# Rescheduling of the second norm2/Strassen operand pass and of the weight hi/lo splitting around the pre-units, with the second-half residual loads moved to another tile tag

A Trainium2 kernel in Tile, reviewed for correctness before it was run.

## The reference

~~~python
import jax, jax.numpy as jnp
from jax import lax
import numpy as np
D_MODEL = 1024
BATCH = 1
SEQ = 128
DEPTH = 1
DEC_BATCH = 1
DEC_SEQ = 1024
PAST_LEN = 128
GRID_W = 64
D_RNN = 1024
N_LRU_HEADS = 4
LRU_HEAD_DIM = D_RNN // N_LRU_HEADS
LRU_C = 8.0
CONV_W = 4
CONV_LEFT = 2
CONV_RIGHT = 1
D_FNET = 512
N_FNET_GROUPS = 8
FNET_GROUP_DIM = D_FNET // N_FNET_GROUPS
N_IN = 2 * D_RNN + D_FNET + 2 * D_MODEL
D_FF = ((8 * D_MODEL + 3 * 256 - 1) // (3 * 256)) * 256
EPS = 1e-6
kernel_name = "hybrid_rglru_fnet_diffusion_step"
def rmsnorm(x, g):
    xf = x.astype(jnp.float32)
    y = xf * lax.rsqrt(jnp.mean(xf * xf, axis=-1, keepdims=True) + EPS)
    return (y * g.astype(jnp.float32)).astype(x.dtype)
def adaln_params(c_silu, ada_w, ada_b):
    mod = c_silu @ ada_w + ada_b
    return [m[:, None, :] for m in jnp.split(mod, 6, axis=-1)]
def depthwise_conv(x, w, b):
    L = x.shape[1]
    xp = jnp.pad(x, ((0, 0), (CONV_LEFT, CONV_RIGHT), (0, 0)))
    y = b
    for k in range(CONV_W):
        y = y + xp[:, k:k + L, :] * w[k]
    return y
def _lin_combine(e1, e2):
    a1, b1 = e1
    a2, b2 = e2
    return a1 * a2, a2 * b1 + b2
def rglru_direction(x, wa, ba, wx, bx, lam, h0, reverse):
    B, L, _ = x.shape
    xh = x.reshape(B, L, N_LRU_HEADS, LRU_HEAD_DIM)
    r = jax.nn.sigmoid(jnp.einsum('blhd,hde->blhe', xh, wa).reshape(B, L, D_RNN) + ba)
    i = jax.nn.sigmoid(jnp.einsum('blhd,hde->blhe', xh, wx).reshape(B, L, D_RNN) + bx)
    log_a = -LRU_C * r * jax.nn.softplus(-lam)
    a = jnp.exp(log_a)
    mult = jnp.sqrt(-jnp.expm1(2.0 * log_a))
    b = mult * (i * x)
    if reverse:
        b = b.at[:, -1].add(a[:, -1] * h0)
    else:
        b = b.at[:, 0].add(a[:, 0] * h0)
    _, h = lax.associative_scan(_lin_combine, (a, b), axis=1, reverse=reverse)
    return h
def rglru_bidir(x, wa, ba, wx, bx, lam, h0_f, h0_b):
    xf = x.astype(jnp.float32)
    h_f = rglru_direction(xf, wa[0].astype(jnp.float32), ba[0].astype(jnp.float32), wx[0].astype(jnp.float32),
                          bx[0].astype(jnp.float32), lam[0].astype(jnp.float32), h0_f.astype(jnp.float32), False)
    h_b = rglru_direction(xf, wa[1].astype(jnp.float32), ba[1].astype(jnp.float32), wx[1].astype(jnp.float32),
                          bx[1].astype(jnp.float32), lam[1].astype(jnp.float32), h0_b.astype(jnp.float32), True)
    out = (h_f + h_b).astype(x.dtype)
    return out, h_f[:, -1].astype(x.dtype), h_b[:, 0].astype(x.dtype)
def fourier_mix(xf, on_grid):
    B, L, _ = xf.shape
    xg = xf.astype(jnp.float32).reshape(B, L, N_FNET_GROUPS, FNET_GROUP_DIM)
    if on_grid:
        rows = L // GRID_W
        xg = xg.reshape(B, rows, GRID_W, N_FNET_GROUPS, FNET_GROUP_DIM)
        f = jnp.fft.fftn(xg, axes=(1, 2, 4), norm="ortho").real
    else:
        f = jnp.fft.fftn(xg, axes=(1, 3), norm="ortho").real
    return f.reshape(B, L, D_FNET).astype(xf.dtype)
def block(x, mod, h0_f, h0_b, on_grid, norm1_g, norm2_g, w_in, b_in, conv_w, conv_b, lru_wa, lru_ba, lru_wx,
          lru_bx, lru_lambda, w_lru_out, w_fnet_out, w_out, ffn_w_in, ffn_w_out):
    shift1, scale1, gate1, shift2, scale2, gate2 = mod
    h = rmsnorm(x, norm1_g) * (1.0 + scale1) + shift1
    z = h @ w_in + b_in
    x_r = z[..., :D_RNN]
    y_r = z[..., D_RNN:2 * D_RNN]
    x_f = z[..., 2 * D_RNN:2 * D_RNN + D_FNET]
    g = jax.nn.sigmoid(z[..., 2 * D_RNN + D_FNET:])
    g_a = g[..., :D_MODEL]
    g_b = g[..., D_MODEL:]
    x_r = depthwise_conv(x_r, conv_w, conv_b)
    rec, hf_last, hb_first = rglru_bidir(x_r, lru_wa, lru_ba, lru_wx, lru_bx, lru_lambda, h0_f, h0_b)
    out_a = (rec * jax.nn.gelu(y_r)) @ w_lru_out
    out_b = fourier_mix(x_f, on_grid) @ w_fnet_out
    mixed = (g_a * out_a + g_b * out_b) @ w_out
    x = x + gate1 * mixed
    h2 = rmsnorm(x, norm2_g) * (1.0 + scale2) + shift2
    uv = h2 @ ffn_w_in
    u = uv[..., :D_FF]
    v = uv[..., D_FF:]
    x = x + gate2 * ((jax.nn.silu(u) * v) @ ffn_w_out)
    return x, hf_last, hb_first
def setup_inputs(seed: int = 0) -> dict:
    key = jax.random.key(seed)
    ks = jax.random.split(key, 26)
    f32 = jnp.float32
    nrm = lambda k, s, sc: jax.random.normal(k, s, f32) * sc
    u = jax.random.uniform(ks[15], (DEPTH, 2, D_RNN), f32, minval=0.9, maxval=0.999)
    a0 = u ** (1.0 / LRU_C)
    lru_lambda = jnp.log(a0) - jnp.log1p(-a0)
    return {
        "x_prompt": nrm(ks[0], (BATCH, SEQ, D_MODEL), 1.0),
        "x_sample": nrm(ks[1], (DEC_BATCH, DEC_SEQ, D_MODEL), 1.0),
        "state_lru": nrm(ks[2], (DEC_BATCH, DEPTH, 2, D_RNN), 0.5),
        "c": nrm(ks[3], (DEC_BATCH, D_MODEL), 1.0),
        "c_ctx": nrm(ks[4], (D_MODEL,), 1.0),
        "norm1_g": 1.0 + nrm(ks[5], (DEPTH, D_MODEL), 0.02),
        "norm2_g": 1.0 + nrm(ks[6], (DEPTH, D_MODEL), 0.02),
        "ada_w": nrm(ks[7], (DEPTH, D_MODEL, 6 * D_MODEL), 0.02),
        "ada_b": nrm(ks[8], (DEPTH, 6 * D_MODEL), 0.02),
        "w_in": nrm(ks[9], (DEPTH, D_MODEL, N_IN), D_MODEL ** -0.5),
        "b_in": nrm(ks[10], (DEPTH, N_IN), 0.02),
        "conv_w": nrm(ks[11], (DEPTH, CONV_W, D_RNN), CONV_W ** -0.5),
        "conv_b": nrm(ks[12], (DEPTH, D_RNN), 0.02),
        "lru_wa": nrm(ks[13], (DEPTH, 2, N_LRU_HEADS, LRU_HEAD_DIM, LRU_HEAD_DIM), LRU_HEAD_DIM ** -0.5),
        "lru_ba": nrm(ks[14], (DEPTH, 2, D_RNN), 0.02),
        "lru_wx": nrm(ks[16], (DEPTH, 2, N_LRU_HEADS, LRU_HEAD_DIM, LRU_HEAD_DIM), LRU_HEAD_DIM ** -0.5),
        "lru_bx": nrm(ks[17], (DEPTH, 2, D_RNN), 0.02),
        "lru_lambda": lru_lambda,
        "w_lru_out": nrm(ks[18], (DEPTH, D_RNN, D_MODEL), D_RNN ** -0.5),
        "w_fnet_out": nrm(ks[19], (DEPTH, D_FNET, D_MODEL), D_FNET ** -0.5),
        "w_out": nrm(ks[20], (DEPTH, D_MODEL, D_MODEL), D_MODEL ** -0.5),
        "ffn_w_in": nrm(ks[21], (DEPTH, D_MODEL, 2 * D_FF), D_MODEL ** -0.5),
        "ffn_w_out": nrm(ks[22], (DEPTH, D_FF, D_MODEL), D_FF ** -0.5),
        "final_g": 1.0 + nrm(ks[23], (D_MODEL,), 0.02),
    }
def reference(x_prompt, x_sample, state_lru, c, c_ctx, norm1_g, norm2_g, ada_w, ada_b, w_in, b_in, conv_w, conv_b,
              lru_wa, lru_ba, lru_wx, lru_bx, lru_lambda, w_lru_out, w_fnet_out, w_out, ffn_w_in, ffn_w_out,
              final_g):
    xp = x_prompt
    xs = x_sample
    B = x_prompt.shape[0]
    zeros = jnp.zeros((B, D_RNN), x_prompt.dtype)
    c_ctx_silu = jax.nn.silu(c_ctx)[None, :]
    c_silu = jax.nn.silu(c)
    layer_states = []
    for l in range(DEPTH):
        lp = (norm1_g[l], norm2_g[l], w_in[l], b_in[l], conv_w[l], conv_b[l], lru_wa[l], lru_ba[l], lru_wx[l],
              lru_bx[l], lru_lambda[l], w_lru_out[l], w_fnet_out[l], w_out[l], ffn_w_in[l], ffn_w_out[l])
        mod_ctx = adaln_params(c_ctx_silu, ada_w[l], ada_b[l])
        mod_lat = adaln_params(c_silu, ada_w[l], ada_b[l])
        xp, hf_last, hb_first = block(xp, mod_ctx, zeros, zeros, False, *lp)
        layer_states.append(jnp.stack([hf_last, hb_first], axis=1))
        xs, _, _ = block(xs, mod_lat, state_lru[:, l, 0], state_lru[:, l, 1], True, *lp)
    new_state_lru = jnp.stack(layer_states, axis=1)
    y_prompt = rmsnorm(xp, final_g)
    y_sample = rmsnorm(xs, final_g)
    return (y_prompt, y_sample, new_state_lru)
_drawn_inputs = setup_inputs
def setup_inputs(seed=0):
    import zlib
    import numpy as np
    out = dict(_drawn_inputs(seed))
    spreads = {}
    factors = {'norm1_g': 4.608, 'norm2_g': 7.801, 'lru_ba': 8.0, 'lru_bx': 7.469, 'final_g': 2.907}
    for name, (base, spread) in spreads.items():
        noise = np.random.default_rng([zlib.crc32(name.encode()), seed]).standard_normal(out[name].shape)
        drawn = base * np.exp(spread * noise) if base else spread * noise
        out[name] = __import__('jax').numpy.asarray(drawn.astype(out[name].dtype))
    for name, factor in factors.items():
        out[name] = (out[name] * factor).astype(out[name].dtype)
    return out
~~~

## The kernel before

This version passed the check below.

Parts that the change does not touch are left out, as marked.

~~~python
import math
import sys
from contextlib import ExitStack
import numpy as np
import concourse.bass as bass
import concourse.tile as tile
from concourse import mybir
from concourse._compat import with_exitstack
F32 = mybir.dt.float32
F32R = mybir.dt.float32r
AF = mybir.ActivationFunctionType
ALU = mybir.AluOpType
PSUM = bass.MemoryType.PSUM
DRAM = bass.MemoryType.DRAM
P = 128
D = 1024
KD = D // P
LAT = 1024
CTX = 128
T = LAT + CTX
CH = T // 3
H = T // 2
HC = H // 2
NPRE = 7
NW = 33
NC = 34
C2 = 2 * NC
NF = 8 * NW + NC
FF = 2816
NJ = FF // P
GRPS = [[0, 1]] + [list(range(s, s + 4)) for s in range(2, NJ, 4)]
EPS = 1e-6
NT = 33
MARGIN = 2.0
_VECS = [("n1g", 8), ("n2g", 8), ("fg", 8), ("b_in", 36), ("cw", 32), ("cb", 8), ("ba", 16), ("bx", 16),
         ("lam", 16), ("st", 16), ("ada_b", 48), ("c", 16)]
VOFF, NV = {}, 0
# ... lines 38 to 42 left out
class Step:
    def __init__(self, t, pe, post=None, pieces=(), pre=None, before=None, quiet=False):
        self.t, self.pe, self.post, self.pieces, self.pre, self.before = t, pe, post, list(pieces), pre, before
        self.quiet, self.after, self.first = quiet, None, False
        self.cap = 3 - max(1, len(self.pieces))
@with_exitstack
def kernel_body(ctx: ExitStack, tc: tile.TileContext, xT, vecs, cbc, bfb, ada1, ada2, w_in, w_xf, gatew,
# ... lines 50 to 52 left out
    cst = ctx.enter_context(tc.tile_pool(name="cst", bufs=1))
    lp = ctx.enter_context(tc.tile_pool(name="lp", bufs=4))
    tp = ctx.enter_context(tc.tile_pool(name="tp", bufs=NT))
    sm = ctx.enter_context(tc.tile_pool(name="sm", bufs=2))
    psa = ctx.enter_context(tc.tile_pool(name="psa", bufs=2, space=PSUM))
    dr = ctx.enter_context(tc.tile_pool(name="dr", bufs=1, space=DRAM))
    pools, open_pools = {}, {}
    def open_pool(key, *defs, **kw):
        for g in reversed(open_pools.pop(key, [])):
            g.__exit__(None, None, None)
        gs = [tc.tile_pool(name=n, bufs=b, reuse_waits="tile", **kw) for n, b in defs]
# ... lines 64 to 80 left out
    def TT(name, dt=F32, shape=(P, T)):
        t = tp.tile(list(shape), dt, name=name, tag="T")
        held.append(t)
        return t
    def LL(name, shape=(P, T)):
        return lp.tile(list(shape), F32, name=name, tag="L")
    def Z(name="z"):
        return pools["psz"].tile([P, 3, 512], F32, name=name, tag="z")
    def G(name="g"):
        return pools["psg"].tile([P, 2, 512], F32, name=name, tag="g")
    def A(name="a"):
        return psa.tile([P, 512], F32, name=name, tag="a")
    gelu_d = dr.tile([KD, P, T], F32, name="gelu_d")
    p_d = dr.tile([KD, P, T], F32, name="p_d")
    sga_d = dr.tile([KD, P, T], F32, name="sga_d")
    sgb_d = dr.tile([KD, P, T], F32, name="sgb_d")
    x2_d = dr.tile([KD, P, T], F32, name="x2_d")
    s_d = dr.tile([NJ, P, T], F32, name="s_d")
    vec = cst.tile([P, NV], F32, name="vec")
    nc_s.dma_start(vec[:], vecs)
    ident = cst.tile([P, P], F32, name="ident")
# ... lines 102 to 118 left out
    ones = cst.tile([P, P], F32, name="ones")
    nc_v.memset(ones, 1.0)
    omean = cst.tile([P, 2], F32, name="omean")
    nc_v.memset(omean, 1.0 / D)
    epst = cst.tile([P, 1], F32, name="epst")
    nc_v.memset(epst, EPS)
    stt = cst.tile([P, 16], F32, name="stt")
    s1 = cst.tile([P, 2, 8], F32, name="s1")
    b1 = cst.tile([P, 2, 8], F32, name="b1")
    mods = cst.tile([P, 4, 2, 8], F32, name="mods")
    s2 = cst.tile([P, 2, 8], F32, name="s2")
    spn = cst.tile([P, 16], F32, name="spn")
    spp = cst.tile([P, 16], F32, name="spp")
    csil = cst.tile([P, 16], F32, name="csil")
    nc_a.activation(csil, V("c", 0, 16), AF.Silu)
    csil3 = csil[:].rearrange("p (k v) -> p k v", v=2)
    c4 = cst.tile([P, 8, 4], F32R, name="c4")
    nc_v.tensor_copy(c4[:, :, 0:2], csil3)
    nc_v.tensor_sub(c4[:, :, 2:4], csil3, c4[:, :, 0:2].bitcast(F32))
    b4 = cst.tile([P, 8, 4], F32R, name="b4")
    sel = cst.tile([4, 2], F32, name="sel")
    bz = cst.tile([P, 4, 2], F32, name="bz")
# ... lines 141 to 146 left out
    def raw_tile():
        return pools["wraw"].tile([P, 1024], F32, name="wr", tag="wr")
# ... lines 149 to 157 left out
    def piece_prep(i):
# ... lines 159 to 162 left out
        h = pools["whl"].tile([P, 2, 1024], F32R, name="hl", tag="hl")
# ... lines 164 to 182 left out
    def weave():
        for f in woven.pop(0) if woven else ():
            f()
    def mm3(ps, hl, wk, ks, xhi, xlo, first, last):
        for k in ks:
            weave()
# ... lines 189 to 191 left out
            for i, (w, xx) in enumerate(passes):
                for c in range(3):
                    nc_t.matmul(ps[:, c, :CH], w, xx[:, c * CH:(c + 1) * CH],
                                start=(k == first and i == 0), stop=(k == last and i == 2))
    def split(src, hi, lo, eng=None):
        (eng or nc_v.tensor_copy)(hi, src)
        nc_v.tensor_sub(lo, src, hi.bitcast(F32))
# ... lines 199 to 209 left out
    def stat_rsqrt(st, n):
        r = sm.tile([P, 18], F32, name="r", tag="r")
        nc_a.activation(r[:, :2 * n], st[:, :2 * n], AF.Sqrt, bias=epst[:])
        rr = sm.tile([P, 18], F32, name="rr", tag="rr")
# ... lines 214 to 217 left out
    def stat_bcast(rr, dst, skip=None):
        for t, o in enumerate(dst):
            dg = sm.tile([P, P], F32, name="dg", tag="dg", bufs=3)
# ... lines 221 to 476 left out
    F = {}
# ... lines 478 to 520 left out
    def dft_a(ct):
        c0 = (ct % 2) * P
        def part(q):
            X = fx["X", ct // 2]
# ... lines 525 to 538 left out
        def ctx_part():
            X = fx["X", ct // 2]
# ... lines 541 to 644 left out
    lbox = {}
    def load_l(key, src, new=None):
        t = (new or LL)("ld")
        nc_s.dma_start(t[:], src)
        lbox[key] = t
    ob_op = {}
    def ob_item(m):
# ... lines 652 to 655 left out
        def prep():
            if m % 2 == 0:
                ob_op[m // 2] = pools["whl"].tile([P, 2, 1024], F32R, name="hl", tag="hl")
            h, r = ob_op[m // 2], box.pop("r")
            s = LL("fe", (P, 512))
            nc_v.tensor_add(s[:, 0:256], r[:, 0:256], r[:, 256:512])
            nc_v.tensor_sub(s[:, 256:512], r[:, 512:768], r[:, 768:1024])
            o = slice((m % 2) * 512, (m % 2) * 512 + 512)
            nc_a.copy(h[:, 0, o], s)
            nc_v.tensor_sub(h[:, 1, o], s, h[:, 0, o].bitcast(F32))
            cost["A"] += 0.6
# ... lines 667 to 669 left out
    def ob_steps(m):
        box = {}
        def part(odd, hl):
            w = ob_op[m // 2]
            ps = box["ps"]
            for k in range(2):
                for i, (we, x_) in enumerate(((0, fhi), (0, flo), (1, fhi))):
                    o = (m % 2) * 512 + odd * 256 + k * P
                    for c in range(2):
                        nc_t.matmul(ps[:, c, :NF], w[:, we, o:o + P], x_[2 * k + odd][:, c, :],
                                    start=(not odd and k == 0 and i == 0), stop=(odd == 1 and k == 1 and i == 2),
                                    skip_group_check=odd == 1)
        def pe_e(hl):
            box["ps"] = G()
            part(0, hl)
            for c in range(2):
                nc_t.matmul(box["ps"][:, c, :NF], nyq["w"][:72, m * P:(m + 1) * P], nyq["x"][:72, c, :], start=False,
                            stop=True)
        def post_e():
            box["e"] = TT("eb", shape=(P, 2, NF))
            nc_a.copy(box["e"], box["ps"][:, :2, :NF])
            cost["A"] += 0.8
        def pe_o(hl):
# ... lines 693 to 699 left out
        def post_o():
            g = TT("gbob")
            sb = lbox.pop(("sgb", m))
            ps, eb = box["ps"], box["e"]
            n = LAT + C2
            rows = ps[:, :2, :8 * NW].rearrange("p h (r w) -> p h r w", w=NW)
            er = eb[:, :, :8 * NW].rearrange("p h (r w) -> p h r w", w=NW)
            nc_a.copy(g[:, :LAT].rearrange("p (h r w) -> p h r w", h=2, w=64)[:, :, :, 0:NW], rows)
            nc_a.copy(g[:, LAT:n].rearrange("p (h n) -> p h n", h=2), ps[:, :2, 8 * NW:NF])
            g3 = g[:, :LAT].rearrange("p (r w) -> p r w", w=64)
            for h, r0, r1, to in ((0, 1, 8, slice(15, 8, -1)), (1, 0, 8, slice(8, 0, -1)), (0, 0, 1, slice(0, 1))):
# ... lines 711 to 728 left out
    def p_tasks():
# ... lines 730 to 733 left out
        def g(k):
# ... lines 735 to 737 left out
            plo[k] = TT(f"plo{k}", F32R)
            split(lbox.pop(("p", k)), phi[k], plo[k], nc_a.copy)
        return [((lambda: (f(0), f(1))), 0, 0)] + [((lambda k=k: g(k)), 1.2, 1.4) for k in range(KD)]
    mx = [[None] * KD, [None] * KD]
    def oa_post(ps, m):
        s = lbox.pop(("sga", m))
        q = lbox.pop(("gbob", m))
        nc_v.tensor_mul(v3(s[:]), ps[:, :, :CH], v3(s[:]))
        nc_v.tensor_add(s, s, q)
        for h in range(2):
            sc = s[:, h * H:(h + 1) * H]
            t = mx[h][m] = TT("mx", F32R, (P, 2, H))
            nc_a.copy(t[:, 0], sc)
            nc_v.tensor_sub(t[:, 1], sc, t[:, 0].bitcast(F32))
        cost["D"] += 4.2
        cost["A"] += 1.4
    x2 = [None] * KD
    acc2 = {}
    def resid(dst, ps, gq, m, src, lo, hi):
        e = min(hi, LAT)
        nc_v.scalar_tensor_tensor(dst[:, lo:e], ps[:, :e - lo], mods[:, gq, 0, m:m + 1], src[:, lo:e],
                                  op0=ALU.mult, op1=ALU.add)
        if e < hi:
            nc_v.scalar_tensor_tensor(dst[:, e:hi], ps[:, e - lo:hi - lo], mods[:, gq, 1, m:m + 1], src[:, e:hi],
                                      op0=ALU.mult, op1=ALU.add)
    def resid2(dst, ps, gq, m, src):
        nc_v.scalar_tensor_tensor(dst[:, :768].rearrange("p (c n) -> p c n", c=2), ps[:, 0:2, :CH],
                                  mods[:, gq, 0, m:m + 1], src[:, :768].rearrange("p (c n) -> p c n", c=2),
                                  op0=ALU.mult, op1=ALU.add)
    def accum_sq(m, lo, hi, add, new=None):
        if lo not in acc2:
            if "a" not in acc2:
                acc2["a"] = LL("acc2")
            acc2[lo] = True
            nc_a.activation(acc2["a"][:, lo:hi], x2[m][:, lo:hi], AF.Square)
        else:
            s = (new or LL)("sq2", shape=(P, hi - lo))
            nc_a.activation(s, x2[m][:, lo:hi], AF.Square)
            add(acc2["a"][:, lo:hi], acc2["a"][:, lo:hi], s)
    def mm_half(ps, w, ks, xs, first=True, last=True):
        for i, k in enumerate(ks):
            weave()
            xhi, xlo = xs(k)
            for j, (e, xx) in enumerate(((0, xhi), (0, xlo), (1, xhi))):
                for c in range(2):
                    nc_t.matmul(ps[:, c, :HC], w(e, k), xx[:, c * HC:(c + 1) * HC],
                                start=(first and i == 0 and j == 0), stop=(last and i == len(ks) - 1 and j == 2), skip_group_check=not first)
    def two(ap):
        return ap.rearrange("p (c n) -> p c n", c=2)
    def wo_step(m, half):
        box = {}
        lo = half * H
        def pe(hl):
            if half == 0:
                w = hl[0]
                if m >= 5:
                    lbox["wo", m] = w
            else:
                w = lbox.pop(("wo", m)) if m >= 5 else hl[0]
            ps = box["ps"] = G()
            mm_half(ps, lambda e, k: w[:, e, k * P:(k + 1) * P], range(KD), lambda k: (mx[half][k][:, 0], mx[half][k][:, 1]))
            if half and m == 3:
                scope_w(1)
                advance(state["prep"] + 4, state["prep"])
            if m == (4 if half else KD - 1):
                mx[half][:] = [None] * KD
        def post():
            src = lbox.pop(("x", m, half))
            ps = box["ps"]
            if half == 0:
                x2[m] = TT(f"x2_{m}")
                nc_v.scalar_tensor_tensor(two(x2[m][:, :H]), ps[:, :, :HC], mods[:, 0, 0, m:m + 1], two(src[:, :H]),
                                          op0=ALU.mult, op1=ALU.add)
            else:
                e = LAT - H - HC
                for v, c, a, n in ((0, 0, 0, HC), (0, 1, 0, e), (1, 1, e, HC - e)):
                    o = c * HC + a
                    nc_v.scalar_tensor_tensor(x2[m][:, H + o:H + o + n], ps[:, c, a:a + n], mods[:, 0, v, m:m + 1],
                                              src[:, o:o + n], op0=ALU.mult, op1=ALU.add)
            nc_p.dma_start(x2_d[m][:, lo:lo + H], x2[m][:, lo:lo + H])
            accum_sq(m, lo, lo + H, nc_v.tensor_add)
            cost["D"] += 1.7
            cost["A"] += 0.8
        def pre():
            t = LL("ld", (P, H))
            nc_s.dma_start(t[:], xT[m][:, lo:lo + H])
            lbox["x", m, half] = t
        return Step(6.4, pe, post, [] if half and m >= 5 else [w_out[m]], pre=pre)
    bop, b22, thi, tlo, top = [None] * KD, [None] * 4, [None] * 4, [None] * 4, [None] * KD
    nb = {}
    spans2 = (((0, H),), ((H, LAT), (LAT, T)))
    def norm2_sum(half):
        st = stat_mean(acc2["a"], *spans2[half])
        if half:
            acc2.clear()
        nb["rr"] = stat_rsqrt(st, 5)
    def norm2_bcast(half):
        if half == 0:
            z = G("bc")
            flat = z[:].rearrange("p c n -> p (c n)")
            nb["bc"] = [flat]
        else:
            nb["bc"] = [A("bc")[:], A("bc")[:]]
        dst, skip = [], []
        for s, o in zip(spans2[half], nb["bc"]):
            for _, c, a, n in token_tiles(*s):
                dst.append(o[:, a - s[0]:a - s[0] + n])
                skip.append(c)
        stat_bcast(nb["rr"], dst, skip)
    def norm2_scale(k, half):
        for v, (s, bc) in enumerate(zip(spans2[half], nb["bc"])):
            o = x2[k][:, s[0]:s[1]]
            nc_v.scalar_tensor_tensor(o, o, s2[:, v, k:k + 1], bc[:, :s[1] - s[0]], op0=ALU.mult, op1=ALU.mult)
    def norm2_shift(k, half):
        for v, s in enumerate(spans2[half]):
            o = x2[k][:, s[0]:s[1]]
            nc_a.activation(o, o, AF.Identity, bias=mods[:, 1, v, k:k + 1])
    def norm2_tasks0():
        def f(k):
            if k == 0:
                norm2_scale(0, 0)
            t = bop[k] = TT("b1", F32R, (P, 2, H))
            o = x2[k][:, :H]
            nc_a.activation(t[:, 0], o, AF.Identity, bias=mods[:, 1, 0, k:k + 1])
            if k + 1 < KD:
                norm2_scale(k + 1, 0)
            nc_v.scalar_tensor_tensor(t[:, 1], o, mods[:, 1, 0, k:k + 1], t[:, 0].bitcast(F32), op0=ALU.add,
                                      op1=ALU.subtract)
            norm2_shift(k, 0)
        return [((lambda k=k: f(k)), 1.6, 1.6) for k in range(KD)]
    def norm2_tasks1():
        def scale(q):
            for k in (q, q + 4):
                norm2_scale(k, 1)
                norm2_shift(k, 1)
            t = b22[q] = TT("b22", F32R, (P, 2, H))
            nc_a.copy(t[:, 0], x2[q + 4][:, H:])
        def t2(q):
            b12, b2, t = x2[q][:, H:], x2[q + 4][:, H:], b22[q]
            nc_v.tensor_sub(x2[q][:, :H], b12, x2[q][:, :H])
            nc_v.tensor_sub(b12, b2, b12)
            nc_v.tensor_sub(t[:, 1], b2, t[:, 0].bitcast(F32))
            nc_v.tensor_sub(b2, b2, x2[q][:, :H])
            top[q + 4] = TT("t2", F32R, (P, 2, H))
            nc_a.copy(top[q + 4][:, 0], b2)
        def t2_lo(q):
            nc_v.tensor_sub(top[q + 4][:, 1], x2[q + 4][:, H:], top[q + 4][:, 0].bitcast(F32))
        def t13(q):
            thi[q], tlo[q] = [TT(n, F32R, (P, 2, H)) for n in ("thi", "tlo")]
            split(two(x2[q][:]), thi[q], tlo[q][:], nc_a.copy)
            x2[q] = None
        def t4(q):
            o = x2[q + 4][:, :H]
            nc_v.tensor_sub(o, o, x2[q + 4][:, H:])
            top[q] = TT("t4", F32R, (P, 2, H))
            split(o, top[q][:, 0], top[q][:, 1], nc_a.copy)
            x2[q + 4] = None
        seq = [(scale, 0), (scale, 1), (t2, 0), (scale, 2), (t2_lo, 0), (t2, 1), (scale, 3), (t2_lo, 1), (t2, 2),
               (t2_lo, 2), (t2, 3), (t2_lo, 3)] + [(t13, q) for q in range(4)] + [(t4, q) for q in range(4)]
        us = {scale: 1.8, t2: 3.0, t2_lo: 0.75, t13: 1.35, t4: 1.5}
        return [((lambda f=f, q=q: f(q)), 0.0, us[f]) for f, q in seq]
    def x_of(name):
        def f(k):
            if name == "B11":
                return bop[k][:, 0], bop[k][:, 1]
            if name == "B21":
                return bop[k + 4][:, 0], bop[k + 4][:, 1]
            if name == "B22":
                return b22[k][:, 0], b22[k][:, 1]
            if name in ("T2", "T4"):
                t = top[k + 4 if name == "T2" else k]
                return t[:, 0], t[:, 1]
            c = name == "T3"
            return thi[k][:, c], tlo[k][:, c]
        return f
    shi, slo = {}, {}
    fbox = {}
    class Unit:
        pass
    unit_of = {}
    def unit_items(j, rest):
        un = unit_of[j]
        ho = lambda: pools["who"].tile([P, 2, 512], F32R, name="ho", tag="ho")
        def load(both):
            un.a1 = raw_tile()
            nc_s.dma_start(un.a1[:], w_uv[j])
            if both:
                un.a2 = raw_tile()
                nc_s.dma_start(un.a2[:], w_uv[NJ + j])
        def parts(src):
            h = ho()
            nc_a.copy(h[:, 0], src)
            nc_v.tensor_sub(h[:, 1], src, h[:, 0].bitcast(F32))
            cost["A"] += 0.6
            cost["D"] += 0.7
            return h
        def s2_():
            un.x = LL("sx", (P, 1024))
            nc_v.tensor_add(un.x[:, 0:512], un.a2[:, 0:512], un.a2[:, 512:])
            nc_v.tensor_sub(un.x[:, 512:], un.a1[:, 0:512], un.a2[:, 0:512])
            nc_v.tensor_sub(un.a2[:, 0:512], un.x[:, 0:512], un.a1[:, 0:512])
            cost["D"] += 2.1
            return parts(un.a2[:, 0:512])
        def s4_():
            nc_v.tensor_sub(un.a1[:, 512:], un.a1[:, 512:], un.a2[:, 0:512])
            h = parts(un.a1[:, 512:])
            un.a1 = un.a2 = un.x = None
            cost["D"] += 0.7
            return h
        def a12_():
            h = parts(un.a1[:, 512:])
            if rest is None:
                un.a1 = None
            return h
        no = lambda: None
        head = [Item(lambda: load(rest is not None), lambda: parts(un.a1[:, 0:512]), 1)]
        a12 = [Item(no, a12_, 1)]
        if rest is None:
            return head + a12
        s2 = [Item((lambda: load(True)) if rest else no, s2_, 1)]
        tail = [Item(no, lambda: parts(un.x[:, 512:]), 1), Item(no, lambda: parts(un.x[:, 0:512]), 1),
                Item(no, lambda: parts(un.a2[:, 512:]), 1), Item(no, s4_, 1)]
        return s2 + tail if rest else head + s2 + a12 + tail
    def unit_steps(j, rest=None, W=None):
        un = unit_of.setdefault(j, Unit())
        items = unit_items(j, rest)
        sps = {}
        def product(name, grp, x, first):
            def pe(hl):
                if first:
                    setattr(un, grp, G())
                w = hl[0]
                mm_half(getattr(un, grp), lambda e, k: w[:, e, k * P:(k + 1) * P], range(4), x_of(x), first)
            return pe
        def ps(grp):
            return getattr(un, grp)[:, :, :HC]
        def e1():
            un.w1 = W()
            nc_a.copy(two(un.w1[:, 0:H]), ps("al"))
            cost["A"] += 0.7
        def e2():
            nc_a.activation(two(un.w1[:, H:T]), ps("al"), AF.Silu)
            un.al = None
            cost["A"] += 0.8
        def e6():
            nc_v.tensor_add(two(un.w1[:, 0:H]), ps("be"), two(un.w1[:, 0:H]))
            un.be = None
            cost["D"] += 0.75
        def e7():
            un.w2 = TT("w2") if j < 3 else LL("w2")
            nc_v.tensor_add(two(un.w2[:, 0:H]), ps("ga"), two(un.w1[:, 0:H]))
            cost["D"] += 0.75
        def e5():
            nc_v.tensor_add(two(un.w2[:, H:T]), ps("de"), two(un.w2[:, 0:H]))
            cost["D"] += 0.75
        def e4():
            nc_v.tensor_add(two(un.w2[:, 0:H]), ps("ga"), two(un.w1[:, 0:H]))
            un.ga = None
            nc_v.tensor_mul(un.w1[:, H:T], un.w1[:, H:T], un.w2[:, 0:H])
            nc_p.dma_start(s_d[j][:, 0:H], un.w1[:, H:T])
            cost["D"] += 1.5
        def e3():
            nc_v.tensor_add(two(un.w1[:, 0:H]), ps("de"), two(un.w1[:, 0:H]))
            un.de = None
            nc_a.activation(un.w1[:, 0:H], un.w1[:, 0:H], AF.Silu)
# ... lines 1003 to 1006 left out
            cost["A"] += 0.8
        todo = {"P1": ("al", "B11", True, e1), "P6": ("be", "T2", True, e6), "P2": ("al", "B21", False, e2),
                "P7": ("ga", "T3", True, e7), "P5": ("de", "T1", True, e5), "P4": ("ga", "T4", False, e4),
                "P3": ("de", "B22", False, e3)}
        order = ["P1", "P2"] if rest is None else ["P6", "P7", "P5", "P4", "P3"] if rest else list(todo)
        for n, item in zip(order, items):
            grp, x, first, post = todo[n]
            st = Step(3.2, product(n, grp, x, first), post, [item])
            st.cap = 3
            sps[n] = st
        return sps
    def s_load(j):
        t = LL("sld")
        nc_s.dma_start(t[:], s_d[j])
        fbox["u", j] = t
    def s_split(j):
        shi[j] = TT("shi", F32R)
        slo[j] = TT("slo", F32R)
        split(fbox.pop(("u", j)), shi[j], slo[j], nc_a.copy)
        cost["D"] += 1.3
        cost["A"] += 1.3
    def fo_step(gi, m):
# ... lines 1029 to 1038 left out
        def post():
            resid2(x2[m], box["ps"], 3, m, x2[m])
            resid(x2[m], box["ps"][:, 2, :], 3, m, x2[m], 768, T)
            cost["D"] += 1.6
            nxt = GRPS[gi + 1]
            if m % 2 == 0 and m // 2 < len(nxt):
                s_load(nxt[m // 2])
            if m % 2 == 1 and m // 2 < len(nxt):
                s_split(nxt[m // 2])
            if m == KD - 1:
                for j in js:
                    del shi[j], slo[j]
        def pre():
            if gi == 0:
                x2[m] = TT(f"x2_{m}")
                nc_s.dma_start(x2[m][:], x2_d[m])
        return Step(1.47 * n, pe, post, [w_ff[gi - 1, m // 2] if n == 4 else w_ff2[m // 4]] if m % per == 0 else [],
                    pre=pre)
    SPANS = ((640, T), (0, CH), (CH, 640))
    def last_step(si, ms):
# ... lines 1059 to 1061 left out
        def pe(hl):
            if hl:
# ... lines 1064 to 1066 left out
                wh, wl = TT("wh", F32R, (P, 1024)), TT("wl", F32R, (P, 1024))
                split(r, wh, wl, nc_a.copy)
                fbox["w"].append((wh, wl))
            ps = Z()
            box["ps"] = ps
# ... lines 1072 to 1074 left out
            for j, b, m in order:
                if si == 2 and ms[0] == 3 and j == js[0] and m == ms[1]:
                    nb["rr"] = stat_sum(acc2["a"], *SPANS[1])
                w = fbox["w"][m // 2]
                o = (m % 2) * 4 + j - js[0]
                whi, wlo = w[0][:, o * P:(o + 1) * P], w[1][:, o * P:(o + 1) * P]
                for i, (ww, xx) in enumerate(((whi, shi[j]), (whi, slo[j]), (wlo, shi[j]))):
                    nc_t.matmul(ps[:, b, :hi - lo], ww, xx[:, lo:hi], start=(j == js[0] and i == 0),
                                stop=(j == js[-1] and i == 2))
        def post():
            for b, m in enumerate(ms):
                resid(x2[m], box["ps"][:, b, :], 3, m, x2[m], lo, hi)
            for m in ms:
                accum_sq(m, lo, hi, nc_v.tensor_add if (si == 2 and m > 5) or (si == 1 and m > 5) else nc_p.tensor_add, TT)
        return Step(0.0, pe, post, [w_ff[len(GRPS) - 2, q] for q in range(3)] if si == 0 and ms[0] == 0 else [])
    def final_bcast(si):
        lo, hi = SPANS[si]
# ... lines 1092 to 1094 left out
    def final_out(si, groups=((0,), (1,), (2,), (3,), (4,), (5,), (6,), (7,)), bc=None):
        lo, hi = SPANS[si]
        bc = nb["bc"] if bc is None else bc
        for ks in groups:
            t = TT("yt", shape=(P, len(ks), hi - lo))
            for i, k in enumerate(ks):
                nc_v.scalar_tensor_tensor(t[:, i], x2[k][:, lo:hi], V("fg", k), bc[:, :hi - lo], op0=ALU.mult,
                                          op1=ALU.mult)
            nc_s.dma_start(y_out[ks[0]:ks[-1] + 1, :, lo:hi].rearrange("k p n -> p k n"), t[:])
    steps = []
    for m in range(KD):
        steps.append(zstep(w_in[8 + m], yr_post, m))
    gbp = zpost_sigmoid_spill(sgb_d, 28)
    gap = zpost_sigmoid_spill(sga_d, 20)
    gs = [zstep(w_in[28 + m], gbp, m) for m in range(KD)] + [zstep(w_in[20 + m], gap, m, free=m == KD - 1) for m in range(KD)]
    def g():
        return gs.pop(0)
    steps += [g() for _ in range(4)]
    for hd in range(4):
        steps.append(zstep(w_in[2 * hd], xr_post, 2 * hd))
        steps.append(zstep(w_in[2 * hd + 1], xr_post, 2 * hd + 1))
        steps.append(g())
        steps.extend(gate_steps(2 * hd))
        steps.append(g())
        steps.extend(gate_steps(2 * hd + 1))
    xf0, xf1 = xf_step(0), xf_step(1)
    da = [dft_a(ct) for ct in range(4)]
# ... lines 1122 to 1124 left out
    steps += [xf0, xf1]
    xf1.before = lambda: woven.extend(one(da[0] + da[1][:4]))
    tail = gs[:]
    gs.clear()
    tail[0].before = lambda: nyq_before() or woven.extend([[da[1][4], db[0][0]]] + one(db[0][1:] + db[1] + da[2][:2]))
    tail[1].before = lambda: woven.extend(one(da[2][2:4]) + [[da[2][4], da[3][0]]] + one(da[3][1:4])
                                                         + [[da[3][4], dc[0][0][0]], [dc[0][0][1], nyq_weights]])
    tail[2].before = lambda: woven.extend(one(dc[0][1] + db[2] + db[3]))
    tail[3].before = lambda: woven.extend(one(dc[1][0] + dc[1][1]))
    steps += tail
    ob = [ob_steps(m) for m in range(KD)]
    ob[0][0].before = lambda: (open_pool("z", ("psg0", 3), space=PSUM), drain())
    pt = [f for f, _, _ in p_tasks()]
    ob[5][0].after = pt[0]
    tail[3].cap = 4
    ob[0][0].pre = lambda: sgb_load(0, 1, 2)
    for m in range(KD):
        ob[m][0].cap = 4 if m < 2 else 2
        if 0 < m < 6:
            ob[m][0].pre = lambda m=m: sgb_load(m + 2)
        if m > 4:
            ob[m][1].after = pt[m - 4]
    steps.append(ob[0][0])
    for m in range(1, KD):
        steps += [ob[m][0], ob[m - 1][1]]
    steps.append(ob[-1][1])
    oa = []
    for m in range(KD):
        s = zstep(w_lru[m], oa_post, m, phi, plo, m == KD - 1)
        s.pre = lambda m=m: load_l(("sga", m), sga_d[m])
        oa.append(s)
    oa[0].before = lambda: ([f() for f in pt[4:]], open_pool("z", ("psz1", 2), space=PSUM))
    steps += oa
    wo1 = [wo_step(m, 0) for m in range(KD)]
    wo1[0].before = lambda: open_pool("z", ("psg1", 3), space=PSUM)
    wo1[6].cap, wo1[7].cap = 1, 0
    steps += wo1
    wo2 = [wo_step(m, 1) for m in (7, 6, 5, 0, 1, 2, 3, 4)]
    wo2[0].cap, wo2[1].cap, wo2[7].cap = 0, 1, 3
    wo2[1].before = lambda: norm2_sum(0)
    p1 = wo2[1].pe
    wo2[1].pe = lambda hl: (p1(hl), norm2_bcast(0))
    wo2[2].before = lambda: (bg.extend(norm2_tasks0()), drain(7))
    for q, n in ((3, 5), (4, 3), (5, 1), (6, 0)):
        wo2[q].before = lambda n=n: drain(n)
    for q in wo2:
        q.quiet = True
    steps += wo2
    spent = [0.0]
    def quota(us):
        while bg and spent[0] < us:
            f, _, cd = bg.pop(0)
            f()
            spent[0] += cd
    def after_tasks(st, last):
        b0, p0 = st.before, last.post
        last.post = None
        st.before = lambda: (b0(), p0())
    pu = [unit_steps(j, None, (lambda: TT("w1")) if j > 2 else (lambda: LL("w1"))) for j in range(NPRE)]
    order = [(0, 1), (1, 1), (0, 2), (1, 2), (2, 1), (3, 1), (2, 2), (4, 1), (3, 2), (5, 1), (4, 2), (6, 1), (5, 2), (6, 2)]
    pre_items = {}
    for i, (j, n) in enumerate(order):
        st = pu[j][f"P{n}"]
        st.quiet = True
        if i == 0:
            st.before = lambda: woven.extend([[], [], [], [lambda: norm2_sum(1)]])
        elif i == 1:
            st.before = lambda: woven.extend([[], [], [lambda: norm2_bcast(1)], []])
            st.after = lambda: bg.extend(norm2_tasks1())
        else:
            st.before = lambda i=i: quota(2.5 * (i - 1))
        st.first = True
        if i > 0:
            after_tasks(st, steps[-1])
        steps.append(st)
    for j in range(NJ):
        us = unit_steps(j, j < NPRE, lambda: TT("w1"))
        if j == 0:
            for n, name in enumerate(("P6", "P7", "P5", "P4")):
                us[name].quiet = True
                us[name].before = lambda n=n: quota((31.0, 32.5, 34.0, 99.0)[n])
                us[name].first = n == 0
            after_tasks(us["P6"], steps[-1])
        if j == NJ - 1:
            p2, p3, p4 = us["P2"].pe, us["P3"].pe, us["P4"].pe
            def last_p2(hl):
                p2(hl)
                bop[:] = [None] * KD
                for q in GRPS[0]:
                    s_load(q)
                    s_split(q)
            def last_p3(hl):
                p3(hl)
                b22[:] = [None] * 4
                hl.clear()
                hls.clear()
                scope_w(2)
                advance(state["prep"] + 2, state["prep"] + 1)
            def last_p4(hl):
                p4(hl)
                for o in (thi, tlo, top):
                    o[:] = [None] * len(o)
            us["P2"].pe, us["P3"].pe, us["P4"].pe = last_p2, last_p3, last_p4
        steps += us.values()
    for gi, js in enumerate(GRPS):
        if gi + 1 < len(GRPS):
            for m in range(KD):
                steps.append(fo_step(gi, m))
            if gi == 0:
                steps[-KD].before = lambda: open_pool("z", ("psz2", 2), space=PSUM)
            continue
        for si in range(3):
            ss = [last_step(si, ms) for ms in ((0, 1, 2), (3, 4, 5), (6, 7))]
            if si == 0:
                ss[0].before = acc2.clear
            elif si == 1:
                ss[1].before = lambda: nb.update(rr=stat_sum(acc2["a"], *SPANS[0]))
                q1 = ss[1].pe
                ss[1].pe = lambda hl, p1=q1: (p1(hl), final_bcast(0))
                ss[2].before = lambda: final_out(0)
            else:
                q1 = ss[1].pe
                ss[1].pe = lambda hl, p1=q1: (p1(hl), final_bcast(1))
                ss[2].before = lambda: final_out(1, [(0, 1), (2, 3)])
            steps += ss
    ends = []
    for s in steps:
        pieces.extend(s.pieces)
        ends.append(len(pieces))
    past = False
    for q in pieces:
        past = past or isinstance(q, Item) and q.scope == 1
        scopes.append(q.scope if isinstance(q, Item) else 2 if past else 0)
    advance(2, 0)
    nc_v.tensor_add(sel, ident[:4, 0:2], ident[:4, 2:4])
# ... lines 1260 to 1263 left out
    def square(k):
        if k == 0:
            accs["a"] = LL("acc")
            nc_a.activation(accs["a"], x[0], AF.Square)
        else:
            sq = LL("sq")
            nc_a.activation(sq, x[k], AF.Square)
            (nc_p if k < 6 else nc_v).tensor_add(accs["a"], accs["a"], sq)
# ... lines 1272 to 1289 left out
    def blocks(*qk):
        for q, k in qk:
            if zz[q] is None:
                zz[q] = Z()
            mm3(zz[q], hls[q], lambda k: k, [k], xshi, xslo, 0, KD - 1)
# ... lines 1295 to 1319 left out
    for q in range(2):
        zc.append(TT("zc"))
        nc_a.copy(v3(zc[q][:]), zz[q][:, :, :CH])
    rr = stat_rsqrt(st, 9)
    row = bias_row(0)
# ... lines 1325 to 1329 left out
    for c in range(3):
        a = A("bc")
        stat_bcast(rr[:, 6 * c:6 * c + 6], [a[:, t * P:(t + 1) * P] for t in range(3)])
        nc_a.copy(bct[:, c * CH:(c + 1) * CH], a[:, :CH])
        blocks((2, c + 1))
    def conv(k):
# ... lines 1336 to 1344 left out
    for k in range(KD):
# ... lines 1346 to 1350 left out
        if k == 3:
            row = bias_row(2)
            zc.append(TT("zc"))
            nc_v.tensor_mul(v3(zc[2][:]), zz[2][:, :, :CH], v3(bct[:]))
            del hls[2]
            zz[2] = None
            advance(7, 6)
        if k == 5:
            bias_cols(2, row)
    zc.append(TT("zc"))
    nc_v.tensor_mul(v3(zc[3][:]), zz[3][:, :, :CH], v3(bct[:]))
    for q in range(2):
# ... lines 1363 to 1368 left out
    del hls[3], bct, rr, st, row
    bg.append((softplus, 0, 5.0))
    bg.extend(ada_tasks())
    tP = 0.0
# ... lines 1373 to 1438 left out
def kernel(**inputs):
# ... lines 1440 to 1480 left out
    for name, a in arrs.items():
        a = np.ascontiguousarray(a)
        arrays[f"in_{name}_dram"] = a
        args.append(nc.dram_tensor(f"in_{name}_dram", a.shape, _mybir.dt.from_np(a.dtype), kind="ExternalInput").ap())
    for i, shape in enumerate([(KD, P, T), (P, 16)]):
        args.append(nc.dram_tensor(f"out_{i}_dram", shape, F32, kind="ExternalOutput").ap())
# ... lines 1487 to 1494 left out
~~~

## The change

The change aims to stop VectorE and ScalarE from waiting on each other around the second half of norm2. Each operand's high-part copy (ScalarE) and low-part subtraction (VectorE) is issued in different steps, through the fixed table `SLOTS` in place of a cost quota. Low parts of the FFN weight pieces are queued in `lows` and issued at the start of the next step, until a `None` marker restores immediate issue. The residual loads of the second `wo_step` half move from tag "L" to tag "T" to relieve the four L slots.

~~~diff
--- before.py
+++ after.py
@@ -814,13 +814,15 @@
                     o = c * HC + a
                     nc_v.scalar_tensor_tensor(x2[m][:, H + o:H + o + n], ps[:, c, a:a + n], mods[:, 0, v, m:m + 1],
                                               src[:, o:o + n], op0=ALU.mult, op1=ALU.add)
             nc_p.dma_start(x2_d[m][:, lo:lo + H], x2[m][:, lo:lo + H])
+            if lows:
+                lows.pop(0)()
             accum_sq(m, lo, lo + H, nc_v.tensor_add)
             cost["D"] += 1.7
             cost["A"] += 0.8
         def pre():
-            t = LL("ld", (P, H))
+            t = (TT if half else LL)("ld", shape=(P, H))
             nc_s.dma_start(t[:], xT[m][:, lo:lo + H])
             lbox["x", m, half] = t
         return Step(6.4, pe, post, [] if half and m >= 5 else [w_out[m]], pre=pre)
     bop, b22, thi, tlo, top = [None] * KD, [None] * 4, [None] * 4, [None] * 4, [None] * KD
@@ -864,39 +866,51 @@
             nc_v.scalar_tensor_tensor(t[:, 1], o, mods[:, 1, 0, k:k + 1], t[:, 0].bitcast(F32), op0=ALU.add,
                                       op1=ALU.subtract)
             norm2_shift(k, 0)
         return [((lambda k=k: f(k)), 1.6, 1.6) for k in range(KD)]
-    def norm2_tasks1():
-        def scale(q):
-            for k in (q, q + 4):
-                norm2_scale(k, 1)
-                norm2_shift(k, 1)
-            t = b22[q] = TT("b22", F32R, (P, 2, H))
-            nc_a.copy(t[:, 0], x2[q + 4][:, H:])
-        def t2(q):
-            b12, b2, t = x2[q][:, H:], x2[q + 4][:, H:], b22[q]
-            nc_v.tensor_sub(x2[q][:, :H], b12, x2[q][:, :H])
-            nc_v.tensor_sub(b12, b2, b12)
-            nc_v.tensor_sub(t[:, 1], b2, t[:, 0].bitcast(F32))
-            nc_v.tensor_sub(b2, b2, x2[q][:, :H])
-            top[q + 4] = TT("t2", F32R, (P, 2, H))
-            nc_a.copy(top[q + 4][:, 0], b2)
-        def t2_lo(q):
-            nc_v.tensor_sub(top[q + 4][:, 1], x2[q + 4][:, H:], top[q + 4][:, 0].bitcast(F32))
-        def t13(q):
-            thi[q], tlo[q] = [TT(n, F32R, (P, 2, H)) for n in ("thi", "tlo")]
-            split(two(x2[q][:]), thi[q], tlo[q][:], nc_a.copy)
-            x2[q] = None
-        def t4(q):
-            o = x2[q + 4][:, :H]
-            nc_v.tensor_sub(o, o, x2[q + 4][:, H:])
-            top[q] = TT("t4", F32R, (P, 2, H))
-            split(o, top[q][:, 0], top[q][:, 1], nc_a.copy)
-            x2[q + 4] = None
-        seq = [(scale, 0), (scale, 1), (t2, 0), (scale, 2), (t2_lo, 0), (t2, 1), (scale, 3), (t2_lo, 1), (t2, 2),
-               (t2_lo, 2), (t2, 3), (t2_lo, 3)] + [(t13, q) for q in range(4)] + [(t4, q) for q in range(4)]
-        us = {scale: 1.8, t2: 3.0, t2_lo: 0.75, t13: 1.35, t4: 1.5}
-        return [((lambda f=f, q=q: f(q)), 0.0, us[f]) for f, q in seq]
+    def n_scale(q):
+        for k in (q, q + 4):
+            norm2_scale(k, 1)
+    def n_shift(q):
+        for k in (q, q + 4):
+            norm2_shift(k, 1)
+        b22[q] = TT("b22", F32R, (P, 2, H))
+        nc_a.copy(b22[q][:, 0], x2[q + 4][:, H:])
+    def n_sums(q):
+        b12, b2, t = x2[q][:, H:], x2[q + 4][:, H:], b22[q]
+        nc_v.tensor_sub(x2[q][:, :H], b12, x2[q][:, :H])
+        nc_v.tensor_sub(b12, b2, b12)
+        nc_v.tensor_sub(t[:, 1], b2, t[:, 0].bitcast(F32))
+        nc_v.tensor_sub(b2, b2, x2[q][:, :H])
+    def n_t2_hi(q):
+        top[q + 4] = TT("t2", F32R, (P, 2, H))
+        nc_a.copy(top[q + 4][:, 0], x2[q + 4][:, H:])
+    def n_t2_lo(q):
+        nc_v.tensor_sub(top[q + 4][:, 1], x2[q + 4][:, H:], top[q + 4][:, 0].bitcast(F32))
+    def n_t13_hi(q):
+        thi[q] = TT("thi", F32R, (P, 2, H))
+        nc_a.copy(thi[q], two(x2[q][:]))
+    def n_t13_lo(q):
+        tlo[q] = TT("tlo", F32R, (P, 2, H))
+        nc_v.tensor_sub(tlo[q][:], two(x2[q][:]), thi[q][:].bitcast(F32))
+        x2[q] = None
+    def n_t4(q):
+        o = x2[q + 4][:, :H]
+        nc_v.tensor_sub(o, o, x2[q + 4][:, H:])
+    def n_t4_hi(q):
+        top[q] = TT("t4", F32R, (P, 2, H))
+        nc_a.copy(top[q][:, 0], x2[q + 4][:, :H])
+    def n_t4_lo(q):
+        nc_v.tensor_sub(top[q][:, 1], x2[q + 4][:, :H], top[q][:, 0].bitcast(F32))
+        x2[q + 4] = None
+    SLOTS = {2: [(n_scale, 0), (n_scale, 1), (n_shift, 0)], 3: [(n_shift, 1), (n_sums, 0)],
+             4: [(n_t2_hi, 0), (n_scale, 2)], 5: [(n_shift, 2), (n_sums, 1), (n_t2_lo, 0)],
+             6: [(n_t2_hi, 1), (n_scale, 3)], 7: [(n_shift, 3), (n_sums, 2), (n_t2_lo, 1)],
+             8: [(n_t2_hi, 2), (n_sums, 3)], 9: [(n_t2_hi, 3), (n_t13_hi, 0), (n_t2_lo, 2)],
+             10: [(n_t13_hi, 1), (n_t2_lo, 3), (n_t13_lo, 0)], 11: [(n_t13_hi, 2), (n_t13_lo, 1), (n_t4, 0)],
+             12: [(n_t13_hi, 3), (n_t4_hi, 0), (n_t13_lo, 2), (n_t4, 1)],
+             13: [(n_t4_hi, 1), (n_t13_lo, 3), (n_t4_lo, 0), (n_t4, 2)], 14: [(n_t4_hi, 2), (n_t4_lo, 1), (n_t4, 3)],
+             15: [(n_t4_hi, 3), (n_t4_lo, 2)], 16: [(n_t4_lo, 3)]}
     def x_of(name):
         def f(k):
             if name == "B11":
                 return bop[k][:, 0], bop[k][:, 1]
@@ -914,8 +928,12 @@
     fbox = {}
     class Unit:
         pass
     unit_of = {}
+    lows = []
+    def low_parts():
+        while lows and lows[0] is not None:
+            lows.pop(0)()
     def unit_items(j, rest):
         un = unit_of[j]
         ho = lambda: pools["who"].tile([P, 2, 512], F32R, name="ho", tag="ho")
         def load(both):
@@ -926,9 +944,13 @@
                 nc_s.dma_start(un.a2[:], w_uv[NJ + j])
         def parts(src):
             h = ho()
             nc_a.copy(h[:, 0], src)
-            nc_v.tensor_sub(h[:, 1], src, h[:, 0].bitcast(F32))
+            low = lambda: nc_v.tensor_sub(h[:, 1], src, h[:, 0].bitcast(F32))
+            if None in lows:
+                low()
+            else:
+                lows.append(low)
             cost["A"] += 0.6
             cost["D"] += 0.7
             return h
         def s2_():
@@ -1169,14 +1191,12 @@
         wo2[q].before = lambda n=n: drain(n)
     for q in wo2:
         q.quiet = True
     steps += wo2
-    spent = [0.0]
-    def quota(us):
-        while bg and spent[0] < us:
-            f, _, cd = bg.pop(0)
-            f()
-            spent[0] += cd
+    def slot(i):
+        low_parts()
+        for f, q in SLOTS.get(i, ()):
+            f(q)
     def after_tasks(st, last):
         b0, p0 = st.before, last.post
         last.post = None
         st.before = lambda: (b0(), p0())
@@ -1186,25 +1206,23 @@
     for i, (j, n) in enumerate(order):
         st = pu[j][f"P{n}"]
         st.quiet = True
         if i == 0:
-            st.before = lambda: woven.extend([[], [], [], [lambda: norm2_sum(1)]])
+            st.before = lambda: (low_parts(), woven.extend([[], [], [], [lambda: norm2_sum(1)]]))
         elif i == 1:
-            st.before = lambda: woven.extend([[], [], [lambda: norm2_bcast(1)], []])
-            st.after = lambda: bg.extend(norm2_tasks1())
+            st.before = lambda: (low_parts(), woven.extend([[], [], [lambda: norm2_bcast(1)], []]))
         else:
-            st.before = lambda i=i: quota(2.5 * (i - 1))
+            st.before = lambda i=i: slot(i)
         st.first = True
         if i > 0:
             after_tasks(st, steps[-1])
         steps.append(st)
     for j in range(NJ):
         us = unit_steps(j, j < NPRE, lambda: TT("w1"))
         if j == 0:
             for n, name in enumerate(("P6", "P7", "P5", "P4")):
-                us[name].quiet = True
-                us[name].before = lambda n=n: quota((31.0, 32.5, 34.0, 99.0)[n])
-                us[name].first = n == 0
+                us[name].quiet = us[name].first = True
+                us[name].before = lambda n=n: (slot(2 * NPRE + n), n == 3 and lows.append(None))
             after_tasks(us["P6"], steps[-1])
         if j == NJ - 1:
             p2, p3, p4 = us["P2"].pe, us["P3"].pe, us["P4"].pe
             def last_p2(hl):
~~~

## The check

The check is the build for the chip, then a run in the instruction-level simulator with its race detector on. The run must end, and the outputs must be finite and agree with the reference within bounds. The ways it can end:

A. it passes
B. a data race: two accesses to the same memory (SBUF, PSUM or DRAM) that nothing orders, a PSUM bank conflict among them
C. a semaphore race: a wait that different increments can meet, or an increment or clear that is not ordered with a wait and can change what the wait sees
D. deadlock or hang: instructions wait on each other for ever, whether the build finds the cycle, the simulator stops, or the run times out
E. NaN or inf turns up in an output or on the way
F. wrong values: finite, but they differ from the reference by more than the check allows
G. a read of memory that was never written or still holds another tile's data, or an access out of bounds
H. the build refuses the kernel: no space, an operand or instruction that the hardware rules do not allow, or a check of the builder such as low-precision accumulation
I. the chip stops the program with an error

## The review, before the run

**Slots of tag "T" (`NT = 33`), the tightest resource.** Live tiles entering slot 2 are 8 `bop` and 8 `x2`, so 16.
- Slots 2 to 9 add 4 `b22`, 4 `t2` and `thi0`. `w1` of units 3 and 4 arrive through `after_tasks` in steps 6 and 8. The total is 27.
- Slot 10 adds `thi1` and `tlo0` and frees `x2[0]`, and then `w1` of unit 5 arrives: 29.
- Slot 11 ends at 30.
- Slot 12 adds `thi3`, `top[0]` and `tlo2` (33), frees `x2[2]`, and `w1` of unit 6 makes 33 again.
- Slot 13 begins with `(n_t4_hi, 1)`, a 34th tile, followed by `tlo3`, before `(n_t4_lo, 0)` in the code.

The old order peaked at exactly 33, so this is new oversubscription.

Does it form a cycle? First writes of the tag keep code order: `top1`, `tlo3`, `top2`, `top3`, `w2` of unit 0. None of the releases they need depends on a later tile:
- `n_t4_lo(0)` writes the already allocated `top[0]` and releases `x2[4]`, so `top1` gets a slot.
- `n_t4_lo(1)` then releases `x2[5]` for `tlo3`.
- `n_t13_lo(3)` releases `x2[3]` for `top2`.
- `n_t4_lo(2)` releases `x2[6]` for `top3`.
- `n_t4_lo(3)` releases `x2[7]` for `w2`.

The end state is 28 operands, 4 `w1` and 1 `w2`, which is 33. The chain closes only because ready VectorE work may pass a blocked first write. Strict code order on VectorE would deadlock.

**T during wo2.** 8 `mx[1]`, 8 `x2`, up to 8 `bop` and two or three `ld` stay below 33. At the end of wo1, 16 `mx`, 8 `x2` and the early `ld` also fit.

**Deferred low parts.** A matmul reads `h[:, 1]`, so the subtraction must be issued first.
- Unit steps have `cap = 3`, so a step's piece is prepared in an earlier step.
- Every step from pre-unit 0 to unit 0's P4 calls `low_parts()` in `before`, with `first` set.
- Pieces prepared in the last wo2 steps are flushed by `lows.pop(0)()` or by step 0.
- P3's piece of unit 0 is flushed by P5's `before` and unit 1's first piece by P4's `before`, and then `lows.append(None)` makes later pieces immediate.
- The driver loop is not shown. The reading of `first` and `cap` is inferred.

**Sources changed while a low part is pending.** `s2_` writes `un.a2[:, 0:512]` before its own `parts`. `s4_` writes `un.a1[:, 512:]` before its own `parts` and only reads `a2`. Units that reuse `a1` across `a12_` and `s4_` (`rest` False) run after the marker. Safe.

**Tile lifetime.** The closures hold only a slice after `un.a1 = None`. `nb["bc"]` already lived on slices alone in the passing version. Safe.

**Tag L.** `w1` of units 0 to 2 and one `sx` make four. The next `sx` waits for low parts that allocate nothing. Safe.

**Operand order in `SLOTS`.**
- For each q: scale, shift, sums. Slots 2/2/3, 2/3/5, 4/5/7 and 6/7/8.
- `t2` high at 4, 6, 8, 9 and low at 5, 7, 9, 10, before P6 at 14.
- `t13` high at 9–12 and low at 10–13, before P7 at 15.
- `t4` low ends at 16, before P4 at 17.
- `b22` is complete at 8, before P3.

Safe.

**norm2 statistics.** `norm2_bcast(1)` is woven into step 1 and the first `n_scale` runs in step 2. The broadcast PSUM tiles are last read in slot 6. Safe.

**PSUM groups.** `e1` still reads `al` before P2 accumulates on it: step 12 against step 13 for unit 6. The `ga` and `de` sequences are unchanged.

**Numerics and types.** The same subtractions run on the same operands. `thi[q][:].bitcast(F32)` matches the old split, and `x2[q] = None` follows the last reader.

**Races.** All ordering comes from tile dependencies. No manual semaphore is added.

Least trust: slot 13, where 33 T tiles are live and two more are requested before the releasing instruction appears in code.

A 72%, B 1%, C 1%, D 14%, E 1%, F 3%, G 4%, H 3%, I 1%.

Forecast: A.

## The result

The version deadlocked.

~~~text
DeadlockException: Deadlock detected!
Tile wr_8085 (needed by I-8086, InstDMACopy from kernel.py::941) is waiting for a slot of tag 'wr' (without tag= or offset=, a tile's tag is its name) of pool 'wraw1' (bufs=4); all of that tag's slots are held by wr_7726, wr_7728, wr_7910, wr_7912.
Tile t4_7976 (needed by I-7977, InstTensorCopy from kernel.py::901) is waiting for a slot of tag 'T' of pool 'tp' (bufs=33); all of that tag's slots are held by b1_7049, b1_7117, b1_7122, b1_7188, b1_7193, b1_7259, b1_7264, b1_7327, b22_7569, b22_7604, b22_7679, b22_7759, t2_7640, t2_7716, t2_7795, t2_7830, t4_7942, thi_7832, thi_7864, thi_7898, thi_7940, tlo_7867, tlo_7900, tlo_7944, w1_7722, w1_7801, w1_7869, w1_7947, x2_3_6652, x2_4_6714, x2_5_6776, x2_6_6833, x2_7_6890.
Tile g_8050 (needed by I-8051, InstMatmult from kernel.py::783) is waiting for a slot of tag 'g' (without tag= or offset=, a tile's tag is its name) of pool 'psg1' (bufs=3); all of that tag's slots are held by g_7838, g_7914, g_8017.
If the tiles on a line above must be live at the same time, raise bufs= for their tag or give some of them another tag.
  line 1505, in kernel: with _tile.TileContext(nc) as tc:
~~~

## The repair

A later version passed the same check. Against the failing version:

~~~diff
--- before.py
+++ after.py
@@ -15,19 +15,19 @@
 P = 128
 D = 1024
 KD = D // P
 LAT = 1024
 CTX = 128
 T = LAT + CTX
 CH = T // 3
 H = T // 2
 HC = H // 2
-NPRE = 7
+NPRE = 6
 NW = 33
 NC = 34
 C2 = 2 * NC
 NF = 8 * NW + NC
 FF = 2816
 NJ = FF // P
 GRPS = [[0, 1]] + [list(range(s, s + 4)) for s in range(2, NJ, 4)]
 EPS = 1e-6
 NT = 33
@@ -900,22 +900,22 @@
         top[q] = TT("t4", F32R, (P, 2, H))
         nc_a.copy(top[q][:, 0], x2[q + 4][:, :H])
     def n_t4_lo(q):
         nc_v.tensor_sub(top[q][:, 1], x2[q + 4][:, :H], top[q][:, 0].bitcast(F32))
         x2[q + 4] = None
     SLOTS = {2: [(n_scale, 0), (n_scale, 1), (n_shift, 0)], 3: [(n_shift, 1), (n_sums, 0)],
              4: [(n_t2_hi, 0), (n_scale, 2)], 5: [(n_shift, 2), (n_sums, 1), (n_t2_lo, 0)],
              6: [(n_t2_hi, 1), (n_scale, 3)], 7: [(n_shift, 3), (n_sums, 2), (n_t2_lo, 1)],
              8: [(n_t2_hi, 2), (n_sums, 3)], 9: [(n_t2_hi, 3), (n_t13_hi, 0), (n_t2_lo, 2)],
-             10: [(n_t13_hi, 1), (n_t2_lo, 3), (n_t13_lo, 0)], 11: [(n_t13_hi, 2), (n_t13_lo, 1), (n_t4, 0)],
+             10: [(n_t13_hi, 1), (n_t2_lo, 3), (n_t13_lo, 0)], 11: [(n_t13_hi, 2), (n_t4, 0), (n_t13_lo, 1)],
              12: [(n_t13_hi, 3), (n_t4_hi, 0), (n_t13_lo, 2), (n_t4, 1)],
-             13: [(n_t4_hi, 1), (n_t13_lo, 3), (n_t4_lo, 0), (n_t4, 2)], 14: [(n_t4_hi, 2), (n_t4_lo, 1), (n_t4, 3)],
-             15: [(n_t4_hi, 3), (n_t4_lo, 2)], 16: [(n_t4_lo, 3)]}
+             13: [(n_t13_lo, 3), (n_t4_lo, 0), (n_t4_hi, 1), (n_t4, 2)], 14: [(n_t4_lo, 1), (n_t4_hi, 2), (n_t4, 3)],
+             15: [(n_t4_lo, 2), (n_t4_hi, 3), (n_t4_lo, 3)]}
     def x_of(name):
         def f(k):
             if name == "B11":
                 return bop[k][:, 0], bop[k][:, 1]
             if name == "B21":
                 return bop[k + 4][:, 0], bop[k + 4][:, 1]
             if name == "B22":
                 return b22[k][:, 0], b22[k][:, 1]
             if name in ("T2", "T4"):
@@ -1195,19 +1195,19 @@
     def slot(i):
         low_parts()
         for f, q in SLOTS.get(i, ()):
             f(q)
     def after_tasks(st, last):
         b0, p0 = st.before, last.post
         last.post = None
         st.before = lambda: (b0(), p0())
     pu = [unit_steps(j, None, (lambda: TT("w1")) if j > 2 else (lambda: LL("w1"))) for j in range(NPRE)]
-    order = [(0, 1), (1, 1), (0, 2), (1, 2), (2, 1), (3, 1), (2, 2), (4, 1), (3, 2), (5, 1), (4, 2), (6, 1), (5, 2), (6, 2)]
+    order = [(0, 1), (1, 1), (0, 2), (1, 2), (2, 1), (3, 1), (2, 2), (4, 1), (3, 2), (5, 1), (4, 2), (5, 2)]
     pre_items = {}
     for i, (j, n) in enumerate(order):
         st = pu[j][f"P{n}"]
         st.quiet = True
         if i == 0:
             st.before = lambda: (low_parts(), woven.extend([[], [], [], [lambda: norm2_sum(1)]]))
         elif i == 1:
             st.before = lambda: (low_parts(), woven.extend([[], [], [lambda: norm2_bcast(1)], []]))
         else:
~~~

## Which parts matter

Each of these was run through the same check:

- only the part of the repair at lines 24 to 24 (from `NPRE = 7`) of the failing version: was refused by the build ("IndexError: list index out of range /   line 1506, in kernel: kernel_body(tc, *args) /   line 1207, in kernel_body: st = pu[j][f"P{n}"]")
- only the part of the repair at lines 909 to 912 (from `10: [(n_t13_hi, 1), (n_t2_lo, 3), (n_t13_lo, 0)], 11: [(n_t13_hi, 2), `) of the failing version: deadlocked, as before
- the repair without its part at lines 909 to 912 (from `10: [(n_t13_hi, 1), (n_t2_lo, 3), (n_t13_lo, 0)], 11: [(n_t13_hi, 2), `) of the failing version: deadlocked, as before
- the repair without its part at lines 1204 to 1204 (from `order = [(0, 1), (1, 1), (0, 2), (1, 2), (2, 1), (3, 1), (2, 2), (4, 1`) of the failing version: was refused by the build ("IndexError: list index out of range /   line 1506, in kernel: kernel_body(tc, *args) /   line 1207, in kernel_body: st = pu[j][f"P{n}"]")

## Why

**The fault.** Slot 13 of `SLOTS` asks for two more tiles of tag "T" before the instruction that frees one without needing a new tile: `13: [(n_t4_hi, 1), (n_t13_lo, 3), (n_t4_lo, 0), (n_t4, 2)]`. The pool has `NT = 33` slots and all are taken at that point.

**The count.** Eight `bop` and eight `x2` make 16.
- Slots 2 to 9 add four `b22`, four `t2`, `thi[0]`, and `w1` of units 3 and 4: 27.
- Slot 10 adds `thi[1]` and `tlo[0]` and frees `x2[0]`; `w1` of unit 5 follows: 29.
- Slot 11 adds `thi[2]` and `tlo[1]` and frees `x2[1]`: 30.
- Slot 12 adds `thi[3]`, `top[0]` and `tlo[2]` and frees `x2[2]`; `w1` of unit 6 follows: 33.

The tool lists exactly this set: eight `b1`, four `b22`, four `t2`, one `t4`, four `thi`, three `tlo`, four `w1`, and `x2_3` to `x2_7`. The waiter `t4_7976` is therefore `top[1]`. Line 901 is the `nc_a.copy` of `n_t4_hi`.

**Who waits for whom.** In code order stand `n_t4_hi(1)` on ScalarE, `n_t13_lo(3)` on VectorE, then `n_t4_lo(0)` on VectorE.
- `top[1]` waits for a slot from `x2[3]` or `x2[4]`.
- `x2[3]` is released after `n_t13_lo(3)`. That first writes `tlo[3]`, which comes after `top[1]` in the tag.
- `x2[4]` is released after `n_t4_lo(0)`. That needs no slot but stands behind `n_t13_lo(3)` on its engine and did not overtake it.

**The other lines.** The `wr` and `g` waiters are numbered after 7976, which fits their being consequences.

`g_7838` lies between `thi_7832` (slot 9) and `thi_7864` (slot 10), so it is `al` of unit 5, from `order[9] = (5, 1)`. Its last reader is `e2`, which `after_tasks` puts behind `slot(13)`, hence behind I-7977 on ScalarE. It is still held, although PE had reached `g_8017`. Engines pass each other; work behind a blocked first write did not pass on its own engine.

**The repair.** Both halves are needed, and the runs say so.
- `NPRE = 6` with the shorter `order` removes `w1` of unit 6, so slot 12 ends at 32. With the old `SLOTS`, `top[1]` is then the 33rd tile and `tlo[3]` the 34th. That run deadlocked.
- The new `SLOTS` rows alone leave 33 live. `tlo[3]` comes first and is the 34th, with `n_t4_lo(0)` next on VectorE. That run deadlocked too.
- Together, `tlo[3]` is the 33rd. `x2[3]` and `x2[4]` then go, and `top[1]` makes 32. From there each `n_t4_lo` precedes the next `n_t4_hi`.

This cures the fault: the tiles fit in code order.

With `NPRE = 6` the `order` must shrink too, or `pu[j]` fails with the IndexError shown. `(n_t4_lo, 3)` moves to row 15 because `slot(2 * NPRE + n)` now stops at 15. The swap in row 11 does not alter the count. The `lows` queue and the move of `ld` to tag "T" have no tile among the T holders.

By the same count, keeping `NPRE = 7` and putting `(n_t4_lo, 0)` and then `(n_t13_lo, 3)` first in row 13, ahead of `(n_t4_hi, 1)`, with each later `n_t4_lo` before the next `n_t4_hi` and `(n_t4_lo, 3)` before `w2` of unit 0, which `e7` requests after P7, would stay at 33 (not run).

**Not settled.** The messages of the partial runs are not printed, so their waiters are counted and not read. Nor does any run show why the scheduler left `n_t4_lo(0)` behind.

## On a chip

The build stops with the exception, so no program reaches a chip. If the same waits were emitted, the engines would hang: the Trainium skill, "Debugging Trainium Hangs", gives an unsatisfiable set of dependencies as one cause of a hang, and "PSUM — Partial Sum Buffer" says the ScalarE and VectorE queues are strict FIFO. No chip run is shown.

## The review in hindsight

The review reached the right place and the right number. It counted 33 live tiles after slot 12, called `(n_t4_hi, 1)` "a 34th tile", and named slot 13 as the place deserving least trust. It then chose A, with D at 14%.

The step that went wrong is the trust put in "The chain closes only because ready VectorE work may pass a blocked first write." The sentence after it, "Strict code order on VectorE would deadlock", was right. That ready work may be reordered was taken for granted, but this kernel runs inside `tc.manual_schedule()` without `engines=`, so VectorE issues its instructions in the order written.

The code gave grounds for doubt. `n_t13_lo(3)` itself first writes a T tile, and it stands directly ahead of `n_t4_lo(0)` on the same engine, so both engines reach a blocked first write before the release. By the review's own count the old order peaked at exactly 33 of 33, so its passing was no evidence that the build can run past an exhausted tag. A tile list that fits only by overtaking on one engine was ground for forecasting D.

## What to carry to other kernels

When a change splits an operation so that a tile is requested in one step and its source is freed in a later one, recount the live tiles of that tag in code order, step by step, against `bufs`. Inside a `tc.manual_schedule()` region without `engines=`, or with that engine listed, if the count passes `bufs` before the freeing instruction appears and that instruction stands behind a blocked first write on its own engine, expect a deadlock; do not rely on the scheduler to move it past. Put the instruction that frees a tile ahead of the next request, and recount whenever either the live set or the order changes, since here neither correction alone was enough.
